# A change to a kernel

A Trainium2 kernel in raw Bass. Each change is traced through the code before it is run; then its result is given, and at the end why.

## The inputs

From the reference program:

~~~python
D_MODEL = 1024
BATCH = 1
SEQ = 2048
DEPTH = 1
ATTN_HEADS = 8
ATTN_KV_HEADS = 2
ATTN_HEAD_DIM = 64
Q_PER_KV = ATTN_HEADS // ATTN_KV_HEADS
WINDOW = 128
ATTN_BLOCK = WINDOW
ATTN_WIDTH = ATTN_HEADS * ATTN_HEAD_DIM
KV_WIDTH = ATTN_KV_HEADS * ATTN_HEAD_DIM
HGRN_HEADS = 4
HGRN_KEY_DIM = 128
HGRN_VAL_DIM = 128
HGRN_WIDTH = HGRN_HEADS * HGRN_VAL_DIM
HGRN_KEY_WIDTH = HGRN_HEADS * HGRN_KEY_DIM
HGRN_CHUNK = 32
MIX_WIDTH = ATTN_WIDTH + HGRN_WIDTH
IN_SPLITS = [ATTN_WIDTH, KV_WIDTH, KV_WIDTH, HGRN_KEY_WIDTH, HGRN_KEY_WIDTH, HGRN_WIDTH, HGRN_WIDTH]
IN_WIDTH = sum(IN_SPLITS)
N_GROUPS = 4
EXPERTS_PER_GROUP = 8
N_EXPERTS = N_GROUPS * EXPERTS_PER_GROUP
TOP_K = 2
EXPERT_FF = D_MODEL // 4
NORM_EPS = 1e-6
NEG_INF = -1e30
CHUNK = 64
N_LEFT_CHUNKS = 8
BAND = (N_LEFT_CHUNKS + 1) * CHUNK
A_HEADS = 8
A_HEAD_DIM = 64
A_WIDTH = A_HEADS * A_HEAD_DIM
REL_CLIP = 256
B_HEADS = 8
B_HEAD_DIM = 64
B_WIDTH = B_HEADS * B_HEAD_DIM
IDX_HEADS = 8
IDX_DIM = 32
def setup_inputs(seed=0):
    out = dict(first_inputs(seed))
    for name, value in second_inputs(seed + 1).items():
        if name != "x":
            out[name + "_2"] = value
    return out
def setup_inputs(seed=0):
    import zlib
    import numpy as np
    out = dict(_drawn_inputs(seed))
    spreads = {}
    factors = {'ln1_pre': 4.233,
     'ln1_post': 4.482,
     'ln2_post': 8.0,
     'attn_sinks': 3.5,
     'attn_out_norm': 5.726,
     'hgrn_lb': 8.0,
     'hgrn_out_norm': 7.426,
     'b_router_group': 8.0,
     'b_router_expert': 5.827,
     'norm_gain_2': 5.774,
     'b_merge_2': 8.0,
     'rel_bias_2': 8.0}
    for name, (base, spread) in spreads.items():
        noise = np.random.default_rng([zlib.crc32(name.encode()), seed]).standard_normal(out[name].shape)
        drawn = base * np.exp(spread * noise) if base else spread * noise
        out[name] = __import__('jax').numpy.asarray(drawn.astype(out[name].dtype))
    for name, factor in factors.items():
        out[name] = (out[name] * factor).astype(out[name].dtype)
    return out
~~~

## The kernel

This version passes the check below. Parts that the changes do not touch are left out, as marked.

~~~python
import math
from contextlib import ExitStack, contextmanager
import numpy as np
import concourse.bass as bass
from concourse import mybir
F32 = mybir.dt.float32
F32R = mybir.dt.float32r
I32 = mybir.dt.int32
U32 = mybir.dt.uint32
ALU = mybir.AluOpType
ACT = mybir.ActivationFunctionType
AX = mybir.AxisListType
P = 128
T = 2048
D = 1024
KD = D // P
NB = T // P
EPS = 1e-6
NEG = -1e30
GONE = -3e38
AH, AKV, HD = 8, 2, 64
AW, KVW = AH * HD, AKV * HD
HH, HK = 4, 128
HW_ = HH * HK
# ... lines 25 to 29 left out
CW, LEFT = 64, 8
BAND = LEFT * CW + P
CLIP = 256
BH = 8
IH, ID = 8, 32
TOPK = 256
# ... lines 36 to 42 stand in the diff
    same = (r[:, None] // CH) == (r[None, :] // CH)
    sq = np.zeros((P, 6, P), np.float32)
    sq[:, C_ID] = np.eye(P)
    sq[:, C_TRI] = same & (r[:, None] <= r[None, :])
# ... lines 47 to 52 left out
    alibi = np.where(((dist >= 0) & (dist < P))[:, None, :], -slopes[None, :, None] * dist[:, None, :], NEG).astype(np.float32)
# ... lines 54 to 74 left out
def semaphores(nc, stage):
    held = []
    def sem(name):
        held.append(nc.alloc_semaphore(f"{stage}_{name}"))
        return held[-1]
    yield sem
    nc.clear_and_free_semaphores(held)
    nc.all_engine_barrier()
def pairs(eng, n, body):
    with eng.Fori(0, n // 2 - 1) as j:
        for u in range(2):
            body(2 * j + u, u, j + 1, False)
    body(n - 2, 0, n // 2, False)
    body(n - 1, 1, n // 2, True)
def settle(g, eng):
    eng.sem_inc(g.tick, 1)
def head(v, out, x):
    return v.tensor_copy(out.bitcast(F32R), x)
def rest(v, out, x, top):
    return v.tensor_tensor(out.bitcast(F32R), x, top, ALU.subtract)
def one_pass(nc, out, lhsT, rhs, **where):
    return nc.tensor.matmul(out, lhsT.bitcast(F32R), rhs.bitcast(F32R), **where)
class Net:
    pass
def stage_modulation(nc, g):
    with ExitStack() as x:
        sb = lambda n, s, d=F32: x.enter_context(nc.sbuf_tensor(n, s, d))
        sem = x.enter_context(semaphores(nc, "modulation"))
# ... lines 103 to 108 left out
        diag = sb("ada_diag", [P, 2, KD, P])
# ... lines 110 to 113 left out
        small, wload, sig, cact, mm, used, diags, grows = map(
            sem, "small_loaded ada_w_loaded c_sigmoid c_silu mod_product mod_added diag_ready gate_rows".split())
        wload = [wload, sem("ada_w_loaded_odd")]
        CHUNKS = 6 * D // 512
# ... lines 118 to 131 left out
            def _(act):
                act.dma_start(g.win1[:], g.w_in[0].rearrange("(k p) n -> p k n", p=P)).then_inc(g.win1_loaded, 16)
                act.wait_ge(small, 16 * 7)
                nc.scalar.activation(ccol[:, 1, :], ccol[:, 0, :], ACT.Sigmoid).then_inc(sig, 1)
# ... lines 136 to 187 left out
        sb = lambda n, s, d=F32: x.enter_context(nc.sbuf_tensor(n, s, d))
        sem = x.enter_context(semaphores(nc, "project1"))
# ... lines 190 to 195 left out
        va = sb("p1_va", [P, 2, P])
# ... lines 197 to 212 left out
            def _(sp):
                for r in range(2):
                    sp.dma_start(lbr[:, r, :], g.hgrn_lb[r:r + 1, :].to_broadcast([P, HW_])).then_inc(lb_loaded, 16)
                def load(i, u, uses, last):
                    sp.wait_ge(x_free, i + 1)
                    sp.dma_start(xb[:, u, :], g.x[0, bass.ds(i * P, P), :]).then_inc(x_loaded[u], 16)
                pairs(sp, NB, load)
# ... lines 220 to 359 left out
def overlapped(eng, n, step, ring=2):
# ... lines 361 to 377 left out
        sb = lambda n, s, d=F32: x.enter_context(nc.sbuf_tensor(n, s, d))
        sem = x.enter_context(semaphores(nc, "mix"))
# ... lines 380 to 400 left out
        at = sb("m_att", [P, AW])
# ... lines 402 to 410 left out
        bank = [x.enter_context(nc.psum_tensor(f"m_bank{b}", [P, 512], F32)) for b in range(8)]
# ... lines 412 to 418 left out
        loaded, x_loaded = ([sem(f"{n}_{u}") for u in range(2)] for n in ("block_loaded", "x_loaded"))
# ... lines 420 to 657 left out
                v.sem_inc(s["loads_free"], 2)
# ... lines 659 to 726 left out
                            v.sem_inc(s["loads_free"], 1)
# ... lines 728 to 769 left out
def stage_route(nc, g):
    with ExitStack() as x:
        sb = lambda n, s, d=F32: x.enter_context(nc.sbuf_tensor(n, s, d))
        sem = x.enter_context(semaphores(nc, "route"))
# ... lines 774 to 792 left out
        consts, arg, expd, arg2, exp2, onehots, counted, routed, zeroed, scattered, tokens = map(
            sem, "consts group_arg group_exp pair_arg pair_exp onehots counted routed ids_zeroed ids_scattered token_ids".split())
        with nc.Block() as block:
            @block.sync
            def _(sp):
                sp.dma_start(ec[:], g.c_expert[:, :]).then_inc(consts, 16)
            @block.scalar
            def _(act):
                act.wait_ge(arg, 1)
                nc.scalar.activation(gt[:], gt[:], ACT.Exp).then_inc(expd, 1)
                act.wait_ge(arg2, 1)
                nc.scalar.activation(gw[:, 1, :], gw[:, 1, :], ACT.Exp).then_inc(exp2, 1)
            @block.tensor
            def _(pe):
                pe.wait_ge(onehots, 1)
                nc.tensor.matmul(pc[:], g.square[:, C_BEFORE, :], both[:], start=True, stop=True)
                nc.tensor.matmul(pt[:], g.square[:, C_ONES, :], both[:], start=True, stop=True).then_inc(counted, 1)
# ... lines 810 to 823 left out
            def _(v):
# ... lines 825 to 903 left out
                for n in range(2):
# ... lines 905 to 915 left out
                    last = V.tensor_tensor(g.route[:, :, n], rk[:, 0, :], rk[:, 1, :], ALU.add)
                    v.drain()
                v.drain().then_inc(routed, 1)
def stage_experts(nc, g):
    RING = 4
# ... lines 921 to 925 left out
        sb = lambda n, s, d=F32: x.enter_context(nc.sbuf_tensor(n, s, d))
        sem = x.enter_context(semaphores(nc, "experts"))
# ... lines 928 to 932 left out
        xT = sb("e_rowsT", [P, KD, P])
# ... lines 934 to 940 left out
        py = x.enter_context(nc.psum_tensor("e_py", [P, 2, 512], F32))
# ... lines 942 to 944 left out
        w_loaded, gathered, stored = ([sem(f"{n}_{u}") for u in range(RING)] for n in ("tile_w_loaded", "gathered", "tile_stored"))
        with nc.Block() as block:
            @block.sync
            def _(sp):
                def load(i, u, uses):
                    e = sp.value_load(g.tile_expert[0:1, bass.ds(i, 1)], min_val=0, max_val=NE - 1)
                    sp.wait_ge(s["w_free"], i + 1)
                    for n, w in enumerate((g.w_exp_gate, g.w_exp_up)):
                        sp.dma_start(wgu[:, u, :, n * FF:(n + 1) * FF], w[0, bass.ds(e, 1)].rearrange("o (k p) f -> p (o k) f", p=P)).then_inc(w_loaded[u], 16)
                    sp.dma_start(wd[:, u, :, :], g.w_exp_down[0, bass.ds(e, 1)].rearrange("o (k p) n -> p (o k) n", p=P)).then_inc(w_loaded[u], 16)
                rings(sp, load)
# ... lines 956 to 1055 left out
def stage_combine(nc, g):
    NW = BH * HD + 2 * HD + IH * ID + ID + IH
    CB = BH * HD + 2 * HD
    with ExitStack() as x:
        sb = lambda n, s, d=F32: x.enter_context(nc.sbuf_tensor(n, s, d))
        sem = x.enter_context(semaphores(nc, "combine"))
# ... lines 1062 to 1071 left out
        xT = sb("b_xT", [P, 2, KD, P])
# ... lines 1073 to 1084 left out
        loaded, gathered, stored_f, stored_t = ([sem(f"{n}_{u}") for u in range(2)] for n in ("block_loaded", "block_gathered", "front_stored", "tail_stored"))
        with nc.Block() as block:
            @block.sync
            def _(sp):
                sp.dma_start(ng[:], g.norm_gain_2[0, :].rearrange("(k p) -> p k", p=P), allow_slow_non_contiguous=True).then_inc(s["w_loaded"], 16)
                wi = g.w_in_2[0].rearrange("(k p) n -> p k n", p=P)
                sp.dma_start(w[:, :, 0:CB], wi[:, :, W2["qb"]:W2["qb"] + CB]).then_inc(s["w_loaded"], 16)
                sp.dma_start(w[:, :, CB:], wi[:, :, W2["iq"]:W2["iq"] + NW - CB]).then_inc(s["w_loaded"], 16)
                def load(i, u, uses, last):
                    sp.wait_ge(s["gather_free"], i + 1)
                    sp.dma_start(xb[:, u, :], g.x1[bass.ds(i * P, P), :]).then_inc(loaded[u], 16)
                    sp.dma_start(rope[:, u, :], g.c_rope[bass.ds(i * P, P), :]).then_inc(loaded[u], 16)
                pairs(sp, NB, load)
# ... lines 1098 to 1143 left out
            def _(act):
                def step(f, t):
# ... lines 1146 to 1155 left out
                    if t:
# ... lines 1157 to 1170 left out
                        for dst, src in ((g.xn3T.rearrange("(k p) t -> p k t", p=P)[:, :, cols], xT[:, u, :, :]),
# ... lines 1172 to 1177 left out
                            act.dma_start(dst, src).then_inc(stored_t[u], 16)
# ... lines 1179 to 1183 left out
            def _(v):
# ... lines 1185 to 1191 left out
                v.wait_ge(s["w_loaded"], 48)
                def fetch_route(i, u):
                    V.tensor_copy(rt[:, u, :], g.route[:, bass.ds(i, 1), :].rearrange("p o n -> p (o n)")).then_inc(s["route_ready"], 1)
                def step(f, t):
# ... lines 1196 to 1202 left out
                    if f:
# ... lines 1204 to 1217 left out
                        v.wait_ge(loaded[u], 32 * uses)
# ... lines 1219 to 1221 left out
                    if t:
                        i, u, uses = t
                        v.wait_ge(s["nat_ready"], i + 1)
                        for at, dh, r, c in ((0, HD, 8, 0), (CB, ID, 4, 16)):
                            q = nat[:, u, at:at + 9 * dh].rearrange("p (h d) -> p h d", d=dh)
                            lo, hi = q[:, :, 0:r], q[:, :, r:2 * r]
                            cos, sin = (rope[:, u, c + k * r:c + k * r + r].unsqueeze(1).to_broadcast([P, 9, r]) for k in range(2))
                            for n, (a_, b_) in enumerate(((lo, cos), (hi, sin), (hi, cos), (lo, sin))):
                                V.tensor_tensor(rot[:, n, :, 0:r], a_, b_, ALU.mult)
                            v.drain()
                            V.tensor_tensor(lo, rot[:, 0, :, 0:r], rot[:, 1, :, 0:r], ALU.subtract)
                            V.tensor_tensor(hi, rot[:, 2, :, 0:r], rot[:, 3, :, 0:r], ALU.add)
                            v.drain()
                        v.drain().then_inc(s["rotated"], 1)
# ... lines 1236 to 1497 stand in the diff
    PAIRS = NH // 2
    KW = BAND if banded else T
    TILES = [min(BAND // P, i + 1) if banded else i + 1 for i in range(NB)]
    WIDTHS = [[512] * (n // 4) + [P * (n % 4)] * (n % 4 > 0) for n in TILES]
    first = [0]
    for widths in WIDTHS:
        first.append(first[-1] + NH * len(widths))
    STEPS = [(i, p) for i in range(NB) for p in range(PAIRS)]
    KH = NH if banded else 1
    PIECE = 512
# ... lines 1508 to 1512 left out
    with ExitStack() as x:
        sb = lambda n, s, d=F32: x.enter_context(nc.sbuf_tensor(f"{name}_{n}", s, d))
        sem = x.enter_context(semaphores(nc, name))
        q = sb("q", [P, 2, NH, P])
        q_parts = [sb(f"q_{part}", [P, 2, NH, P]) for part in ("head", "rest")]
# ... lines 1518 to 1520 left out
        if banded:
            bias = sb("bias", [P, NH, KW])
# ... lines 1523 to 1525 left out
        else:
            bias = sb("pen", [P, 2, T])
# ... lines 1528 to 1532 left out
        L = sb("sums", [P, 2, NH])
# ... lines 1534 to 1537 left out
        const, qk, s_read, m_ready, p_ready, tp, pt_read, pv, scaled, y_ready, bias_ready, ext_stored, rows_stored = map(
            sem, "consts_loaded qk_done scores_read max_ready probs_ready probsT_done probsT_read pv_done probs_scaled gated bias_ready table_stored rows_stored".split())
        q_ready, k_head, k_ready, raw_free = map(sem, "q_parts_ready k_heads_ready k_parts_ready raw_free".split())
        q_loaded, pen_loaded, gate_loaded, stored, raw_loaded = ([sem(f"{n}_{u}") for u in range(2)] for n in ("q_loaded", "pen_loaded", "gate_loaded", "stored", "raw_loaded"))
        v_loaded = [sem(f"v_loaded_{n}") for n in range(4)]
# ... lines 1543 to 1547 left out
        with nc.Block() as block:
            @block.sync
            def _(sp):
# ... lines 1551 to 1559 left out
                def load_v(grp):
                    rows = (g.va2 if banded else g.vb)[pad + grp * 512:pad + (grp + 1) * 512, :]
# ... lines 1562 to 1592 left out
            def _(pool):
                for i in range(NB):
                    u = i % 2
                    pool.wait_ge(q_loaded[u], 32 * (i // 2 + 1))
                    if i >= 2:
                        pool.wait_ge(qk, first[i - 1])
                    settle(g, pool)
                    head(nc.gpsimd, q_parts[0][:, u, :, :], q[:, u, :, :])
                    pool.drain()
                    rest(nc.gpsimd, q_parts[1][:, u, :, :], q[:, u, :, :], q_parts[0][:, u, :, :]).then_inc(q_ready, 1)
# ... lines 1603 to 1689 left out
                def evacuate(i, p, c, m):
                    n, w = turned(i, p, c, m), WIDTHS[i][c]
                    act.wait_ge(tp, n + 1)
                    if n >= 4:
                        act.wait_ge(pv, (n - 4) // 2 + 1)
                    nc.scalar.activation(PT[:, n % 4, 0:w], bt[n % TB][:, 0:w], ACT.Copy).then_inc(pt_read, 1)
# ... lines 1696 to 1775 left out
def stage_output(nc, g):
    with ExitStack() as x:
        sb = lambda n, s, d=F32: x.enter_context(nc.sbuf_tensor(n, s, d))
        sem = x.enter_context(semaphores(nc, "output"))
# ... lines 1780 to 1791 left out
        w_loaded, half_ready, br, br_read, merged, out_done, out_read, res, ssq, msq, rs, freed, front_free = map(
            sem, "w_loaded half_ready branch_done branch_read merged out_done out_read residual sum_squares mean_square rs_ready loads_free front_free".split())
        loaded, x_loaded, stored = ([sem(f"{n}_{u}") for u in range(2)] for n in ("loaded", "x_loaded", "stored"))
        with nc.Block() as block:
            @block.sync
            def _(sp):
                sp.dma_start(fg[:], g.final_norm_gain_2.rearrange("(o n) -> o n", o=1).to_broadcast([P, D])).then_inc(w_loaded, 16)
                def load(i, u, uses, last):
                    sp.wait_ge(front_free, i + 1)
                    cols = bass.ds(i * P, P)
                    for n, src in enumerate((g.yaT, g.ybT)):
                        sp.dma_start(y[:, u, n, :, :], src.rearrange("(k p) t -> p k t", p=P)[:, :, cols]).then_inc(loaded[u], 16)
                    sp.dma_start(gz[:, u, :, :], g.gzT.rearrange("(k p) t -> p k t", p=P)[:, :, cols]).then_inc(loaded[u], 16)
                    sp.wait_ge(freed, i + 1)
                    sp.dma_start(xb[:, u, :], g.x2[cols, :]).then_inc(x_loaded[u], 16)
                pairs(sp, NB, load)
# ... lines 1808 to 1822 left out
            def _(pe):
# ... lines 1824 to 1826 left out
                def branches(i, u, uses):
                    pe.wait_ge(loaded[u], 48 * uses)
                    for n in range(2):
                        for m in range(2):
                            pe.wait_ge(br_read, 4 * i + 2 * n + m + 1)
                            for c in range(4):
                                for k in range(4):
                                    at = (4 * m + c) * P
# ... lines 1835 to 1849 left out
            def _(act):
                for u in range(2):
                    act.sem_inc(stored[u], 16)
                def step(f, t):
                    if t:
                        i, u, uses = t
                        act.wait_ge(res, 3 * i + 2)
                        nc.scalar.activation(junk[:], r[:, u, :], ACT.Square, accum_out=sm[:, 0:1]).then_inc(ssq, 1)
                        act.wait_ge(res, 3 * i + 3)
                        act.dma_start(g.out[0, bass.ds(i * P, P), :], r[:, u, :]).then_inc(stored[u], 16)
# ... lines 1860 to 1863 left out
            def _(v):
                V = nc.vector
                v.sem_inc(freed, 2)
                v.sem_inc(front_free, 2)
                v.wait_ge(w_loaded, 16)
                def step(f, t):
                    if f:
                        i, u, uses = f
                        for n in range(2):
                            for m in range(2):
                                v.wait_ge(br, 4 * i + 2 * n + m + 1)
                                ks = slice(4 * m, 4 * m + 4)
# ... lines 1876 to 1878 left out
                    if t:
# ... lines 1880 to 1885 left out
                        v.drain().then_inc(freed, 1)
# ... lines 1887 to 1891 left out
                overlapped(v, NB, step)
_INS = ["x", "c", "ln1_pre", "ln1_post", "ln2_pre", "ln2_post", "w_ada", "b_ada", "w_in", "attn_sinks", "attn_out_norm",
        "hgrn_lb", "hgrn_out_norm", "w_out", "w_router_group", "b_router_group", "w_router_expert", "b_router_expert",
# ... lines 1895 to 1901 stand in the diff
        sb = lambda n, s, d=F32: x.enter_context(nc.sbuf_tensor(n, s, d))
        g.square = sb("square", [P, 6, P])
        g.scale = sb("norm_scale", [P, 2, KD])
        g.shift = sb("norm_shift", [P, 2, KD])
        g.gate = sb("gate_rows", [P, 2, D])
        g.tick = x.enter_context(nc.semaphore("tick"))
        g.win1_loaded = x.enter_context(nc.semaphore("win1_loaded"))
        with nc.sbuf_tensor("win1", [P, KD, IN1], F32) as g.win1:
# ... lines 1910 to 1912 left out
        g.route = sb("route", [P, NB, 4], I32)
        g.tile_expert = sb("tile_expert", [P, NT], I32)
        stage_mix(nc, g)
# ... lines 1916 to 1925 stand in the diff
        g.w_last = sb("w_last", [P, KD, D])
        stage_attend(nc, g, False)
        stage_output(nc, g)
# ... lines 1929 to 1948 left out
~~~

## The check

Each version is built for the chip and then run in the instruction-level simulator with its race detector on. The run must end, and the outputs must be finite and agree with the reference within bounds. A version can fail by a data race, a semaphore race, a deadlock, NaN or inf, wrong values, a read of memory that it has not written, or a refusal by the build. The simulator fills memory that was never written with NaN and refuses most reads of bytes that still belong to an earlier tile.

## Change 1, to the kernel above

~~~diff
--- before.py
+++ after.py
@@ -36,7 +36,6 @@
 ROPE = 24
 W2 = dict(qa=0, ka=512, va=1024, ga=1536, qb=2048, kb=2560, vb=2624, gb=2688, iq=3200, ik=3456, iw=3488, za=3496, zb=4520)
 IN2 = 5544
-NA = 5 * 512
 C_ID, C_TRI, C_AFTER, C_BEFORE, C_ONES, C_CHUNK = range(6)
 def shape_constants():
     r = np.arange(P)
@@ -1236,262 +1235,259 @@
                         v.sem_inc(s["gather_free"], 1)
                 fetch_route(0, 0)
                 overlapped(v, NB, step)
-GROUPS = T // 512
-def growing(eng, unit, body):
-    for q in range(GROUPS):
-        start = 4 * unit * (q * (q + 1) // 2)
-        with eng.Fori(0, 2) as j:
-            for u in range(2):
-                body(4 * q + 2 * j + u, u, 2 * q + j + 1, start + (2 * j + u) * (unit * (q + 1)), q)
-def stage_index_scores(nc, g):
+LATE = [(name, W2[name] + c * P, c) for name, n in (("qa", 4), ("ka", 4), ("va", 4), ("ga", 4), ("gb", 4), ("za", 8), ("zb", 8)) for c in range(n)]
+def stage_late(nc, g):
+    TG = T // 512
+    UNITS = [(t, c) for t in range(TG) for c in range(len(LATE))]
+    BLOCKS = list(range(2, NB))
+    WIDE = [P * (i + 1) for i in BLOCKS]
+    AT = [sum(WIDE[:b]) for b in range(len(BLOCKS) + 1)]
+    CHUNKS = [[512] * (n // 512) + [n % 512] * (n % 512 > 0) for n in WIDE]
+    DOTS = [(b, h, c) for b in range(len(BLOCKS)) for h in range(IH) for c in range(len(CHUNKS[b]))]
+    FIRST = [sum(IH * len(w) for w in CHUNKS[:b]) for b in range(len(BLOCKS) + 1)]
+    DB, RB, WB, OB = 6, 6, 4, 4
+    NBL = len(BLOCKS)
+    def program():
+        order, credit, dots = [], 0.0, 0
+        for n, (t, c) in enumerate(UNITS):
+            natural = LATE[c][0] == "va"
+            for m in range(4 * KD if natural else KD):
+                order.append(("product", n, m))
+                if n >= 2:
+                    credit += 0.375 if natural else 1.5
+                while credit >= 1.0 and dots < len(DOTS):
+                    order.append(("dot", dots, 0))
+                    dots, credit = dots + 1, credit - 1.0
+            order.append(("end", n, 0))
+        return order
+    ORDER = program()
     with ExitStack() as x:
         sb = lambda n, s, d=F32: x.enter_context(nc.sbuf_tensor(n, s, d))
-        sem = x.enter_context(semaphores(nc, "index_scores"))
-        ik = sb("i_k", [P, T])
-        iq = sb("i_q", [P, 2, IH, P])
-        qs = sb("i_q_parts", [P, 2, IH, P])
-        ks = sb("i_k_parts", [P, T])
-        iw = sb("i_w", [P, 2, IH])
-        caus = sb("i_causal", [P, 2, 4 * P])
-        rel = sb("i_relu", [P, 4, 512])
-        sc = sb("i_score", [P, 2, T])
-        pl = [x.enter_context(nc.psum_tensor(f"i_logits{n}", [P, 512], F32)) for n in range(8)]
-        k_loaded, parts, dot, relu, acc, freed, sc_free = map(sem, "ik_loaded parts_ready dots_done relu_done accumulated loads_free score_free".split())
-        loaded, stored = ([sem(f"{n}_{u}") for u in range(2)] for n in ("iq_loaded", "score_stored"))
+        sem = x.enter_context(semaphores(nc, "late"))
+        xT = sb("l_xT", [P, 2, KD, 512])
+        w = sb("l_w", [P, WB, KD, P])
+        out = sb("l_out", [P, OB, 512])
+        bm = sb("l_bmerge", [P, 2 * KD])
+        ks = sb("l_k_parts", [P, T])
+        iq = sb("l_q", [P, 2, IH, P])
+        qs = sb("l_q_parts", [P, 2, IH, P])
+        iw = sb("l_iw", [P, NB, IH])
+        diag = sb("l_diagonal", [P, 2, P])
+        rel = sb("l_relu", [P, RB, 512])
+        sc = sb("l_score", [P, AT[-1]])
+        work = sb("l_work", [P, 2, T])
+        ik, tie, rank = work[:, 0, :], work[:, 0, :], work[:, 1, :]
+        bit, least, trial, enough = (sb(f"l_{n}", [P, NBL], I32) for n in ("bit", "least", "trial", "enough"))
+        count, floor = (sb(f"l_{n}", [P, NBL]) for n in ("count", "floor"))
+        pd = [x.enter_context(nc.psum_tensor(f"l_dot{n}", [P, 512], F32)) for n in range(DB)]
+        pu = [x.enter_context(nc.psum_tensor(f"l_unit{n}", [P, 512], F32)) for n in range(2)]
+        (bm_loaded, iw_loaded, mask_loaded, k_loaded, k_head, k_ready, q_head, q_ready, dot, relu, acc, done, read, zeroed, zero_stored, pen_ready, pen_stored) = map(
+            sem, ("bmerge_loaded iw_loaded mask_loaded ik_loaded k_head k_parts_ready q_head q_parts_ready dot_done relu_done accumulated "
+                  "unit_done unit_read zeroed zero_stored penalty_ready penalty_stored").split())
+        xT_loaded, q_loaded = ([sem(f"{n}_{u}") for u in range(2)] for n in ("xT_loaded", "iq_loaded"))
+        w_loaded = [sem(f"w_loaded_{u}") for u in range(WB)]
+        stored = [sem(f"stored_{u}") for u in range(OB)]
+        wi = g.w_in_2[0].rearrange("(k p) n -> p k n", p=P)
+        score = lambda b: sc[:, AT[b]:AT[b + 1]]
         with nc.Block() as block:
             @block.sync
             def _(sp):
-                wi = g.w_in_2[0].rearrange("(k p) n -> p k n", p=P)
+                def load_w(n):
+                    at = LATE[UNITS[n][1]][1]
+                    sp.dma_start(w[:, n % WB, :, :], wi[:, :, at:at + P]).then_inc(w_loaded[n % WB], 16)
+                def load_x(t):
+                    sp.dma_start(xT[:, t % 2, :, :], g.xn3T.rearrange("(k p) t -> p k t", p=P)[:, :, t * 512:(t + 1) * 512]).then_inc(xT_loaded[t % 2], 16)
+                load_w(0)
+                load_x(0)
+                for n in range(1, WB):
+                    load_w(n)
+                load_x(1)
+                for n, (t, c) in enumerate(UNITS):
+                    if n + WB < len(UNITS):
+                        sp.wait_ge(done, n + 1)
+                        load_w(n + WB)
+                        if c == len(LATE) - 1 and t + 2 < TG:
+                            load_x(t + 2)
+                    sp.wait_ge(read, n + 1)
+                    o, (name, _, cc) = out[:, n % OB, :], LATE[c]
+                    cols = slice(t * 512, (t + 1) * 512)
+                    rows = slice(cc * P, (cc + 1) * P)
+                    if name == "va":
+                        sp.dma_start(g.va2[LEFT * CW + t * 512:LEFT * CW + (t + 1) * 512, rows].rearrange("(b p) n -> p b n", p=P),
+                                     o.rearrange("p (b n) -> p b n", b=4)).then_inc(stored[n % OB], 16)
+                    elif name == "ka":
+                        sp.dma_start(g.ka2T[rows, LEFT * CW + t * 512:LEFT * CW + (t + 1) * 512], o).then_inc(stored[n % OB], 16)
+                    else:
+                        dst = {"qa": g.qa2T, "ga": g.sgaT, "gb": g.sgbT, "za": g.gzT, "zb": g.gzT[D:2 * D, :]}[name]
+                        sp.dma_start(dst[rows, cols], o).then_inc(stored[n % OB], 16)
+                for u in range(OB):
+                    sp.wait_ge(stored[u], 16 * (len(UNITS) // OB))
+            @block.gpsimd
+            def _(pool):
                 for n in range(4):
-                    sp.dma_start(ik[n * ID:(n + 1) * ID, :], g.ikT[:, :]).then_inc(k_loaded, 16)
-                def load(i, u, uses, at, q):
-                    sp.wait_ge(freed, i + 1)
+                    pool.dma_start(ik[n * ID:(n + 1) * ID, :], g.ikT[:, :]).then_inc(k_loaded, 16)
+                def load_q(b):
                     for n in range(4):
-                        sp.dma_start(iq[n * ID:(n + 1) * ID, u, :, :], g.iqT.rearrange("(h d) t -> d h t", d=ID)[:, :, bass.ds(i * P, P)]).then_inc(loaded[u], 16)
-                    sp.dma_start(iw[:, u, :], g.iw[bass.ds(i * P, P), :]).then_inc(loaded[u], 16)
-                    sp.dma_start(caus[:, u, :], g.c_causal[bass.ds(i - 4 * q, 1), :, :].rearrange("o p n -> p (o n)")).then_inc(loaded[u], 16)
-                growing(sp, IH, load)
-                sp.dma_start(g.w_late[:, :, 0:2048], wi[:, :, 0:2048]).then_inc(g.w_late_loaded, 16)
-                sp.dma_start(g.w_late[:, :, 2048:NA], wi[:, :, W2["gb"]:W2["gb"] + 512]).then_inc(g.w_late_loaded, 16)
+                        pool.dma_start(iq[n * ID:(n + 1) * ID, b % 2, :, :],
+                                       g.iqT.rearrange("(h d) t -> d h t", d=ID)[:, :, BLOCKS[b] * P:(BLOCKS[b] + 1) * P]).then_inc(q_loaded[b % 2], 16)
+                load_q(0)
+                load_q(1)
+                pool.dma_start(diag[:, 1, :], g.c_causal[0, :, 0:P]).then_inc(mask_loaded, 16)
+                nc.gpsimd.memset(diag[:, 0, :], 0.0).then_inc(zeroed, 1)
+                nc.gpsimd.memset(rank, 0.0).then_inc(zeroed, 1)
+                pool.wait_ge(zeroed, 2)
+                pool.wait_ge(mask_loaded, 16)
+                zeros = rank.rearrange("p (c t) -> p c t", c=4)
+                pool.dma_start(g.ka2T.rearrange("(c p) t -> p c t", p=P)[:, :, 0:LEFT * CW], zeros).then_inc(zero_stored, 16)
+                pool.dma_start(g.va2[0:LEFT * CW, :].rearrange("(c p) n -> p c n", p=P), zeros).then_inc(zero_stored, 16)
+                pool.dma_start(g.pen[0:P, 0:P], diag[:, 1, :]).then_inc(zero_stored, 16)
+                pool.dma_start(g.pen[P:2 * P, 0:2 * P].rearrange("p (a n) -> p a n", a=2), diag[:]).then_inc(zero_stored, 16)
+                for b in range(NBL):
+                    pool.wait_ge(q_head, b + 1)
+                    part = qs[64:P, b % 2, :, :]
+                    nc.gpsimd.tensor_tensor(part.bitcast(F32R), iq[64:P, b % 2, :, :], part, ALU.subtract).then_inc(q_ready, 1)
+                    if b + 2 < NBL:
+                        pool.wait_ge(q_ready, b + 1)
+                        load_q(b + 2)
+                for b in range(NBL):
+                    pool.wait_ge(pen_ready, b + 1)
+                    i = BLOCKS[b]
+                    pool.dma_start(g.pen[i * P:(i + 1) * P, 0:WIDE[b]], score(b)).then_inc(pen_stored, 16)
+                pool.wait_ge(pen_stored, 16 * NBL)
             @block.tensor
             def _(pe):
-                pe.wait_ge(parts, 1)
-                def body(i, u, uses, at, q):
-                    pe.wait_ge(parts, i + 2)
-                    for h in range(IH):
-                        for c in range(q + 1):
-                            n = h * (q + 1) + c
-                            pe.wait_ge(relu, at + n + 1)
-                            one_pass(nc, pl[n % 8][:, :], qs[:, u, h, :], ks[:, c * 512:(c + 1) * 512], start=True, stop=True).then_inc(dot, 1)
-                growing(pe, IH, body)
+                def product(n, m):
+                    t, c = UNITS[n]
+                    if m == 0:
+                        pe.wait_ge(w_loaded[n % WB], 16 * (n // WB + 1))
+                        if c == 0:
+                            pe.wait_ge(xT_loaded[t % 2], 16 * (t // 2 + 1))
+                        if n >= 2:
+                            pe.wait_ge(read, n - 1)
+                    k = m % KD
+                    if LATE[c][0] == "va":
+                        j = m // KD
+                        mm = nc.tensor.matmul(pu[n % 2][:, j * P:(j + 1) * P], xT[:, t % 2, k, j * P:(j + 1) * P], w[:, n % WB, k, :], start=(k == 0), stop=(k == KD - 1))
+                        if m == 4 * KD - 1:
+                            mm.then_inc(done, 1)
+                    else:
+                        mm = nc.tensor.matmul(pu[n % 2][:, :], w[:, n % WB, k, :], xT[:, t % 2, k, :], start=(k == 0), stop=(k == KD - 1))
+                        if m == KD - 1:
+                            mm.then_inc(done, 1)
+                def index_dot(d):
+                    b, h, c = DOTS[d]
+                    if h == 0 and c == 0:
+                        pe.wait_ge(q_ready, b + 1)
+                    if d == 0:
+                        pe.wait_ge(k_ready, 1)
+                    if d >= DB:
+                        pe.wait_ge(relu, d - DB + 1)
+                    n = CHUNKS[b][c]
+                    one_pass(nc, pd[d % DB][:, 0:n], qs[:, b % 2, h, :], ks[:, c * 512:c * 512 + n], start=True, stop=True).then_inc(dot, 1)
+                for kind, n, m in ORDER:
+                    if kind == "product":
+                        product(n, m)
+                    elif kind == "dot":
+                        index_dot(n)
             @block.scalar
             def _(act):
-                def body(i, u, uses, at, q):
-                    for n in range(IH * (q + 1)):
-                        act.wait_ge(dot, at + n + 1)
-                        act.wait_ge(acc, at + n + 1)
-                        nc.scalar.activation(rel[:, n % 4, :], pl[n % 8][:, :], ACT.Relu).then_inc(relu, 1)
-                growing(act, IH, body)
-            @block.vector
-            def _(v):
-                v.sem_inc(freed, 2)
-                v.sem_inc(relu, 8)
-                v.sem_inc(acc, 4)
-                v.sem_inc(sc_free, 2)
-                V = nc.vector
-                v.wait_ge(k_loaded, 64)
-                head(V, ks[:], ik[:])
-                v.drain()
-                for n in (1, 3):
-                    rest(V, ks[n * ID:(n + 1) * ID, :], ik[n * ID:(n + 1) * ID, :], ks[n * ID:(n + 1) * ID, :])
-                v.drain().then_inc(parts, 1)
-                def body(i, u, uses, at, q):
-                    v.wait_ge(loaded[u], 96 * uses)
-                    head(V, qs[:, u, :, :], iq[:, u, :, :])
-                    v.drain()
-                    rest(V, qs[64:P, u, :, :], iq[64:P, u, :, :], qs[64:P, u, :, :])
-                    v.drain().then_inc(parts, 1)
-                    v.wait_ge(sc_free, i + 1)
-                    for h in range(IH):
-                        for c in range(q + 1):
-                            cols = sc[:, u, c * 512:(c + 1) * 512]
-                            n = h * (q + 1) + c
-                            v.wait_ge(relu, at + n + 9)
-                            if h:
-                                nc.vector.scalar_tensor_tensor(out=cols, in0=rel[:, n % 4, :], scalar=iw[:, u, h:h + 1], in1=cols,
-                                                               op0=ALU.mult, op1=ALU.add).then_inc(acc, 1)
-                            else:
-                                nc.vector.tensor_scalar(cols, rel[:, n % 4, :], iw[:, u, h:h + 1], None, ALU.mult).then_inc(acc, 1)
-                        v.drain()
-                    nc.vector.tensor_tensor(cols, cols, caus[:, u, :], ALU.add)
-                    v.drain().then_inc(freed, 1)
-                growing(v, IH, body)
-            @block.gpsimd
-            def _(pool):
-                def body(i, u, uses, at, q):
-                    pool.wait_ge(freed, i + 3)
-                    settle(g, pool)
-                    n = 512 * (q + 1)
-                    pool.dma_start(g.score[bass.ds(i * P, P), 0:n], sc[:, u, 0:n]).then_inc(stored[u], 16)
-                    pool.wait_ge(stored[u], 16 * uses)
-                    pool.sem_inc(sc_free, 1)
-                growing(pool, IH, body)
-def stage_select(nc, g):
-    with ExitStack() as x:
-        sb = lambda n, s, d=F32: x.enter_context(nc.sbuf_tensor(n, s, d))
-        sem = x.enter_context(semaphores(nc, "select"))
-        w = g.w_late
-        xT = sb("s_xT", [P, 2, KD, P])
-        out = sb("s_out", [P, 2, NA])
-        bm = sb("s_bmerge", [P, 2 * KD])
-        score = [sb(f"s_score{u}", [P, 4, 512 * (GROUPS - 1 + u)]) for u in range(2)]
-        work = sb("s_work", [P, 2, T])
-        tie, rank = work[:, 0, :], work[:, 1, :]
-        bit = sb("s_bit", [P, 4], I32)
-        least = sb("s_least", [P, 4], I32)
-        trial = sb("s_trial", [P, 4], I32)
-        enough = sb("s_enough", [P, 4], I32)
-        count = sb("s_count", [P, 4])
-        floor = sb("s_floor", [P, 4])
-        bank = [x.enter_context(nc.psum_tensor(f"s_bank{n}", [P, 512], F32)) for n in range(8)]
-        w1_loaded, w2_loaded, done, read, pen_ready, pen_stored, zeroed, zero_stored = map(
-            sem, "w1_loaded w2_loaded group_done group_read penalty_ready penalty_stored zeroed zero_stored".split())
-        sc_loaded, xT_loaded, stored = ([sem(f"{n}_{u}") for u in range(2)] for n in ("score_loaded", "xT_loaded", "stored"))
-        wi = g.w_in_2[0].rearrange("(k p) n -> p k n", p=P)
-        with nc.Block() as block:
-            @block.sync
-            def _(sp):
-                sp.dma_start(bm[:], g.b_merge_2[0].rearrange("a (k p) -> p (a k)", p=P), allow_slow_non_contiguous=True).then_inc(w1_loaded, 16)
-                def load(before, groups):
-                    def body(i, u, uses, last):
-                        sp.wait_ge(done, 10 + before + groups * (i - 1))
-                        sp.dma_start(xT[:, u, :, :], g.xn3T.rearrange("(k p) t -> p k t", p=P)[:, :, bass.ds(i * P, P)]).then_inc(xT_loaded[u], 16)
-                    return body
-                pairs(sp, NB, load(0, 5))
-                sp.wait_ge(done, 10 + 5 * NB)
-                sp.dma_start(w[:, :, 0:2048], wi[:, :, W2["za"]:IN2]).then_inc(w2_loaded, 16)
-                pairs(sp, NB, load(5 * NB, 4))
-            @block.tensor
-            def _(pe):
-                pe.sem_inc(done, 10)
-                pe.sem_inc(read, 5)
-                pe.wait_ge(g.w_late_loaded, 32)
-                pe.wait_ge(w1_loaded, 16)
-                def body(i, u, uses, last):
-                    pe.wait_ge(xT_loaded[u], 16 * uses)
-                    for q in range(5):
-                        pe.wait_ge(read, 5 * i + q + 1)
-                        b = bank[q]
-                        for c in range(4) if q != 2 else (None,):
-                            for k in range(KD):
-                                if c is not None:
-                                    at = q * 512 + c * P
-                                    mm = nc.tensor.matmul(b[:, c * P:(c + 1) * P], w[:, k, at:at + P], xT[:, u, k, :], start=(k == 0), stop=(k == KD - 1))
-                                else:
-                                    mm = nc.tensor.matmul(b[:, :], xT[:, u, k, :], w[:, k, q * 512:(q + 1) * 512], start=(k == 0), stop=(k == KD - 1))
-                        mm.then_inc(done, 1)
-                pairs(pe, NB, body)
-                pe.wait_ge(w2_loaded, 16)
-                pe.wait_ge(read, 5 * NB + 5)
-                def body2(i, u, uses, last):
-                    pe.wait_ge(xT_loaded[u], 16 * uses + 16 * NB // 2)
-                    for q in range(4):
-                        pe.wait_ge(read, 5 * NB + 4 * i + q + 2)
-                        for c in range(4):
-                            for k in range(KD):
-                                at = (q * 4 + c) * P
-                                mm = nc.tensor.matmul(bank[q][:, c * P:(c + 1) * P], w[:, k, at:at + P], xT[:, u, k, :], start=(k == 0), stop=(k == KD - 1))
-                        mm.then_inc(done, 1)
-                pairs(pe, NB, body2)
-            @block.scalar
-            def _(act):
-                zeros = out[:, 0, :]
-                act.wait_ge(zeroed, 1)
-                act.dma_start(g.ka2T.rearrange("(c p) t -> p c t", p=P)[:, :, 0:LEFT * CW], zeros[:, 0:2048].rearrange("p (c t) -> p c t", c=4)).then_inc(zero_stored, 16)
-                act.dma_start(g.va2[0:LEFT * CW, :].rearrange("(c p) n -> p c n", p=P), zeros[:, 0:2048].rearrange("p (c t) -> p c t", c=4)).then_inc(zero_stored, 16)
-                act.wait_ge(zero_stored, 32)
-                for u in range(2):
-                    act.sem_inc(stored[u], 80)
-                def body(i, u, uses, last):
-                    act.wait_ge(stored[u], 80 * uses)
-                    for q, (f, scale) in enumerate(((ACT.Copy, HD ** -0.5), (ACT.Copy, 1.0), (ACT.Copy, 1.0), (ACT.Silu, 1.0), (ACT.Silu, 1.0))):
-                        act.wait_ge(done, 10 + 5 * i + q + 1)
-                        nc.scalar.activation(out[:, u, q * 512:(q + 1) * 512], bank[q][:, :], f, scale=scale).then_inc(read, 1)
-                    act.wait_ge(read, 5 * i + 10)
-                    cut = lambda q: out[:, u, q * 512:(q + 1) * 512].rearrange("p (c t) -> p c t", c=4)
-                    act.dma_start(g.qa2T.rearrange("(c p) t -> p c t", p=P)[:, :, bass.ds(i * P, P)], cut(0)).then_inc(stored[u], 16)
-                    act.dma_start(g.ka2T.rearrange("(c p) t -> p c t", p=P)[:, :, bass.ds(i * P + LEFT * CW, P)], cut(1)).then_inc(stored[u], 16)
-                    act.dma_start(g.va2[bass.ds(i * P + LEFT * CW, P), :], out[:, u, 1024:1536]).then_inc(stored[u], 16)
-                    act.dma_start(g.sgaT.rearrange("(c p) t -> p c t", p=P)[:, :, bass.ds(i * P, P)], cut(3)).then_inc(stored[u], 16)
-                    act.dma_start(g.sgbT.rearrange("(c p) t -> p c t", p=P)[:, :, bass.ds(i * P, P)], cut(4)).then_inc(stored[u], 16)
-                pairs(act, NB, body)
-                def body2(i, u, uses, last):
-                    act.wait_ge(stored[u], 80 * (NB // 2 + 1) + 16 * (uses - 1))
-                    for q in range(4):
-                        act.wait_ge(done, 10 + 5 * NB + 4 * i + q + 1)
-                        for c in range(4):
-                            n = 4 * q + c
-                            mm = nc.scalar.activation(out[:, u, n * P:(n + 1) * P], bank[q][:, c * P:(c + 1) * P], ACT.Sigmoid, bias=bm[:, n:n + 1])
-                        mm.then_inc(read, 1)
-                    act.wait_ge(read, 5 * NB + 5 + 4 * i + 4)
-                    act.dma_start(g.gzT.rearrange("(c p) t -> p c t", p=P)[:, :, bass.ds(i * P, P)], out[:, u, 0:2048].rearrange("p (c t) -> p c t", c=16)).then_inc(stored[u], 16)
-                pairs(act, NB, body2)
-                for u in range(2):
-                    act.wait_ge(stored[u], 80 * (NB // 2 + 1) + 16 * (NB // 2))
-            @block.gpsimd
-            def _(pool):
-                def load(q):
-                    n = 512 * (q + 1)
-                    pool.dma_start(score[q % 2][:, :, 0:n], g.score[q * 512:(q + 1) * 512, 0:n].rearrange("(b p) n -> p b n", p=P)).then_inc(sc_loaded[q % 2], 16)
-                load(0)
-                load(1)
-                for q in range(GROUPS):
-                    n = 512 * (q + 1)
-                    for b in range(4):
-                        pool.wait_ge(pen_ready, 4 * q + b + 1)
-                        pool.dma_start(g.pen[(4 * q + b) * P:(4 * q + b + 1) * P, 0:n], score[q % 2][:, b, 0:n]).then_inc(pen_stored, 16)
-                    pool.wait_ge(pen_stored, 64 * (q + 1))
-                    if q + 2 < GROUPS:
-                        load(q + 2)
+                act.dma_start(iw[:], g.iw.rearrange("(b p) h -> p b h", p=P)).then_inc(iw_loaded, 16)
+                act.dma_start(bm[:], g.b_merge_2[0].rearrange("a (k p) -> p (a k)", p=P), allow_slow_non_contiguous=True).then_inc(bm_loaded, 16)
+                def q_heads(b):
+                    act.wait_ge(q_loaded[b % 2], 64 * (b // 2 + 1))
+                    if b >= 2:
+                        act.wait_ge(dot, FIRST[b - 1])
+                    nc.scalar.activation(qs[:, b % 2, :, :].bitcast(F32R), iq[:, b % 2, :, :], ACT.Copy).then_inc(q_head, 1)
+                def positive(d):
+                    b, h, c = DOTS[d]
+                    n = CHUNKS[b][c]
+                    act.wait_ge(dot, d + 1)
+                    if d >= RB:
+                        act.wait_ge(acc, d - RB + 1)
+                    nc.scalar.activation(rel[:, d % RB, 0:n], pd[d % DB][:, 0:n], ACT.Relu).then_inc(relu, 1)
+                    if d + 1 == FIRST[b + 1] and b + 2 < NBL:
+                        q_heads(b + 2)
+                def evacuate(n):
+                    name, _, cc = LATE[UNITS[n][1]]
+                    act.wait_ge(done, n + 1)
+                    if n >= OB:
+                        act.wait_ge(stored[n % OB], 16 * (n // OB))
+                    o = out[:, n % OB, :]
+                    if name in ("za", "zb"):
+                        if n < len(LATE):
+                            act.wait_ge(bm_loaded, 16)
+                        col = cc + (KD if name == "zb" else 0)
+                        nc.scalar.activation(o, pu[n % 2][:, :], ACT.Sigmoid, bias=bm[:, col:col + 1]).then_inc(read, 1)
+                    elif name in ("ga", "gb"):
+                        nc.scalar.activation(o, pu[n % 2][:, :], ACT.Silu).then_inc(read, 1)
+                    else:
+                        nc.scalar.activation(o, pu[n % 2][:, :], ACT.Copy, scale=HD ** -0.5 if name == "qa" else 1.0).then_inc(read, 1)
+                act.wait_ge(k_loaded, 64)
+                nc.scalar.activation(ks[:].bitcast(F32R), ik, ACT.Copy).then_inc(k_head, 1)
+                q_heads(0)
+                q_heads(1)
+                for kind, n, m in ORDER:
+                    if kind == "dot":
+                        positive(n)
+                    elif kind == "end":
+                        evacuate(n)
             @block.vector
             def _(v):
                 V = nc.vector
-                V.memset(out[:, 0, :], 0.0).then_inc(zeroed, 1)
-                for q in range(GROUPS):
-                    n = 512 * (q + 1)
-                    s = score[q % 2]
-                    v.wait_ge(sc_loaded[q % 2], 16 * (q // 2 + 1))
-                    def count_from(at_least, op=ALU.is_ge):
-                        for b in range(4):
-                            unread = work[:, b // 2, :].bitcast(mybir.dt.bfloat16)[:, b % 2 * T:b % 2 * T + n]
-                            V.tensor_scalar(unread, s[:, b, 0:n], at_least(b), None, op, ALU.add, accum_out=count[:, b:b + 1])
+                v.wait_ge(k_head, 1)
+                for n in (1, 3):
+                    part = slice(n * ID, (n + 1) * ID)
+                    rest(V, ks[part, :], ik[part, :], ks[part, :])
+                v.drain().then_inc(k_ready, 1)
+                v.wait_ge(iw_loaded, 16)
+                v.wait_ge(mask_loaded, 16)
+                for d, (b, h, c) in enumerate(DOTS):
+                    n = CHUNKS[b][c]
+                    cols = sc[:, AT[b] + c * 512:AT[b] + c * 512 + n]
+                    gain = iw[:, BLOCKS[b], h:h + 1]
+                    v.wait_ge(relu, d + 1)
+                    if h:
+                        V.scalar_tensor_tensor(out=cols, in0=rel[:, d % RB, 0:n], scalar=gain, in1=cols, op0=ALU.mult, op1=ALU.add).then_inc(acc, 1)
+                    else:
+                        V.tensor_scalar(cols, rel[:, d % RB, 0:n], gain, None, ALU.mult).then_inc(acc, 1)
+                    if c == len(CHUNKS[b]) - 1:
                         v.drain()
-                    V.memset(bit[:], 1 << 30)
-                    count_from(lambda b: 0.0)
-                    V.tensor_scalar(least[:], count[:], float(TOPK), -1.0, ALU.is_lt, ALU.mult)
-                    v.drain()
-                    with v.Fori(0, 31):
-                        V.tensor_tensor(trial[:], least[:], bit[:], ALU.bitwise_xor)
-                        v.drain()
-                        V.tensor_scalar(bit[:], bit[:], 1, None, ALU.logical_shift_right)
-                        count_from(lambda b: trial[:, b:b + 1].bitcast(F32))
-                        V.tensor_scalar(enough[:], count[:], float(TOPK), None, ALU.is_ge)
-                        v.drain()
-                        V.copy_predicated(least[:], enough[:], trial[:])
-                        v.drain()
-                    V.tensor_scalar(floor[:], least[:].bitcast(F32), 0.9 * NEG, None, ALU.max)
-                    count_from(lambda b: least[:, b:b + 1].bitcast(F32), ALU.is_gt)
-                    for b in range(4):
-                        row = s[:, b, 0:n]
-                        V.tensor_scalar(tie[:, 0:n], row, least[:, b:b + 1].bitcast(F32), None, ALU.is_equal)
-                        v.drain()
-                        V.tensor_tensor_scan(rank[:, 0:n], tie[:, 0:n], tie[:, 0:n], count[:, b:b + 1], ALU.add, ALU.bypass)
-                        v.drain()
-                        V.scalar_tensor_tensor(out=rank[:, 0:n], in0=rank[:, 0:n], scalar=float(TOPK), in1=tie[:, 0:n], op0=ALU.is_gt, op1=ALU.mult)
-                        v.drain()
-                        V.scalar_tensor_tensor(out=row, in0=row, scalar=floor[:, b:b + 1], in1=rank[:, 0:n], op0=ALU.is_lt, op1=ALU.max)
-                        v.drain()
-                        V.tensor_scalar(row, row, NEG, None, ALU.mult).then_inc(pen_ready, 1)
+                        if h == IH - 1:
+                            last = sc[:, AT[b + 1] - P:AT[b + 1]]
+                            V.tensor_tensor(last, last, diag[:, 1, :], ALU.add)
+                v.drain()
+                def count_from(at_least, op=ALU.is_ge):
+                    for b in range(NBL):
+                        unread = work[:, b // 2 % 2, :].bitcast(mybir.dt.bfloat16)[:, b % 2 * T:b % 2 * T + WIDE[b]]
+                        V.tensor_scalar(unread, score(b), at_least(b), None, op, ALU.add, accum_out=count[:, b:b + 1])
+                    v.drain()
+                v.wait_ge(zero_stored, 64)
+                V.memset(bit[:], 1 << 30)
+                count_from(lambda b: 0.0)
+                V.tensor_scalar(least[:], count[:], float(TOPK), -1.0, ALU.is_lt, ALU.mult)
+                v.drain()
+                with v.Fori(0, 31):
+                    V.tensor_tensor(trial[:], least[:], bit[:], ALU.bitwise_xor)
+                    v.drain()
+                    V.tensor_scalar(bit[:], bit[:], 1, None, ALU.logical_shift_right)
+                    count_from(lambda b: trial[:, b:b + 1].bitcast(F32))
+                    V.tensor_scalar(enough[:], count[:], float(TOPK), None, ALU.is_ge)
+                    v.drain()
+                    V.copy_predicated(least[:], enough[:], trial[:])
+                    v.drain()
+                V.tensor_scalar(floor[:], least[:].bitcast(F32), 0.9 * NEG, None, ALU.max)
+                count_from(lambda b: least[:, b:b + 1].bitcast(F32), ALU.is_gt)
+                for b in range(NBL):
+                    row, n = score(b), WIDE[b]
+                    V.tensor_scalar(tie[:, 0:n], row, least[:, b:b + 1].bitcast(F32), None, ALU.is_equal)
+                    v.drain()
+                    V.tensor_tensor_scan(rank[:, 0:n], tie[:, 0:n], tie[:, 0:n], count[:, b:b + 1], ALU.add, ALU.bypass)
+                    v.drain()
+                    V.scalar_tensor_tensor(out=rank[:, 0:n], in0=rank[:, 0:n], scalar=float(TOPK), in1=tie[:, 0:n], op0=ALU.is_gt, op1=ALU.mult)
+                    v.drain()
+                    V.scalar_tensor_tensor(out=row, in0=row, scalar=floor[:, b:b + 1], in1=rank[:, 0:n], op0=ALU.is_lt, op1=ALU.max)
+                    v.drain()
+                    V.tensor_scalar(row, row, NEG, None, ALU.mult).then_inc(pen_ready, 1)
 def stage_attend(nc, g, banded):
     name = "banded" if banded else "sparse"
     NH = 8
@@ -1895,7 +1891,7 @@
         "w_exp_gate", "w_exp_up", "w_exp_down", "norm_gain_2", "w_in_2", "b_merge_2", "rel_bias_2", "w_branch_a_2",
         "w_branch_b_2", "w_out_2", "final_norm_gain_2"]
 _SCRATCH = dict(qaT=(AW, T), kaT=(KVW, P + T), va=(P + T, KVW), hg5=(T, 5, HW_), x1=(T, D), xn2=(T, D), ids=((NT * P, 1), I32), ys=(NT * P, D), x2=(T, D), xn3T=(D, T), qbT=(BH * HD, T), kbT=(HD, T),
-                iqT=(IH * ID, T), ikT=(ID, T), vb=(T, HD), iw=(T, IH), score=(T, T), pen=(T, T),
+                iqT=(IH * ID, T), ikT=(ID, T), vb=(T, HD), iw=(T, IH), pen=(T, T),
                 qa2T=(512, T), ka2T=(512, LEFT * CW + T), va2=(LEFT * CW + T, 512), sgaT=(512, T), sgbT=(512, T), gzT=(2 * D, T), rel_ext=(8, BAND + P), rel_rows=(P, 8, BAND + P), yaT=(512, T), ybT=(512, T))
 def build(nc, g):
     with ExitStack() as x:
@@ -1916,10 +1912,7 @@
         stage_route(nc, g)
         stage_experts(nc, g)
         stage_combine(nc, g)
-        g.w_late_loaded = x.enter_context(nc.semaphore("w_late_loaded"))
-        with nc.sbuf_tensor("w_late", [P, KD, NA], F32) as g.w_late:
-            stage_index_scores(nc, g)
-            stage_select(nc, g)
+        stage_late(nc, g)
         stage_attend(nc, g, True)
         g.w_out_loaded = x.enter_context(nc.semaphore("w_out_loaded"))
         g.w_branches = sb("w_branches", [P, 2, 4, D])
~~~

### Trace

1. Hunks in order.
- `NA` goes.
- `GROUPS`, `growing`, `stage_index_scores` and `stage_select` go. `stage_late` comes with its SBUF tensors, six `pd` and two `pu` PSUM banks, and new semaphores.
- `_SCRATCH` loses `score`.
- `build` drops `w_late` and `w_late_loaded` and calls `stage_late`.

2. Space. Bytes per partition: xT 32768, w 16384, out 8192, bm 64, ks 8192, iq 8192, qs 8192, iw 512, diag 1024, rel 12288. For `sc`, AT[-1] = 128·(3+…+16) = 17024 columns, 68096 bytes. Then work 16384 and six small tensors of 56 bytes, 336. The sum is 180624. The printed globals (square 3072, scale and shift 128, gate 8192, route 256, tile_expert small) give about 192500. The Trainium skill's SBUF page puts the usable size near 208 KiB, 212992, so roughly 20 KB remains. PSUM uses 6 + 2 = 8 banks, exactly all of them.

3. Unit counts. LATE has 5·4 + 2·8 = 36 entries and UNITS 144. DOTS has 8·(1+1+4·2+4·3+4·4) = 304. Credit per unit is 12 (8·1.5 or 32·0.375), so 304 dots are placed after about 26 units. None is left over. The final wait is `16 * (len(UNITS) // OB)` = 576, and each slot gets 36 stores.

4. Weight and xT rings. Load n+4 waits `done` ≥ n+1, meaning unit n has finished with slot n%4. PE unit 4 waits w_loaded[0] ≥ 32. `load_x(2)` is issued at n=35 after done ≥ 36, when all t=0 products are finished. PE at t=2 waits xT_loaded[0] ≥ 32. Can increments mix on one semaphore? No: each reload follows products that waited for the previous load.

5. `out` and `pu`. Unit 4's evacuation waits stored[0] ≥ 16; unit 143 waits stored[3] ≥ 560, which is 35 stores. PE at n=2 waits read ≥ 1, so bank 0 has been read. At n=143 it waits read ≥ 142, which covers unit 141 on bank 1. For `va`, four groups share one bank but each ends at k=7 before the next `start`; the has_written clearing affects only finished sums. Dots interleaved between them use other banks.

6. Dot rings. Dot 6 waits relu ≥ 1; dot 303 waits relu ≥ 298, the reader of dot 297 in the same bank. ACT at d=6 waits acc ≥ 1 before overwriting rel slot 0. Both rings are closed by `relu` and `acc`.

7. Can PE, ACT, Pool and SP form a cycle? PE and ACT both walk ORDER. Before PE issues product n it needs evacuation n-2, which lies earlier in ORDER. ACT's evacuation needs stored n-4, which SP issues after done and read of earlier units. For q: q_heads(0) and (1) come first. At the end of block b, ACT runs q_heads(b+2), which needs load_q(b+2), issued after q_ready ≥ b+1. Pool reaches that from q_head ≥ b+1 alone, and PE block b+1 already has its head. Vector needs only k_ready, iw, mask and relu. No cycle appears.

8. `qs` and `iq` contents. ACT writes all 128 partitions of qs; Pool subtracts on 64..127 after q_head. PE waits q_ready ≥ b+1, which is transitive over q_head. Rewriting slot 0 for b=2 waits dot ≥ FIRST[1], which is 8, all of block 0. `load_q(b+2)` overwrites iq only after both readers signalled. Pool reads SBUF only, so its operands are legal. ACT writes F32R through a Copy; both one_pass operands carry F32R writers.

9. The aliases in `work`. Row 0 is `ik`: four DMAs, k_loaded ≥ 64, ACT reads it, then Vector's `rest` reads it and drains. Vector first writes row 0 in count_from, much later. ACT's read is ordered by `v.wait_ge(k_head, 1)`. Row 1 is the zeros source: Pool memsets, waits zeroed ≥ 2, and two DMAs read it. Vector's first write follows `v.wait_ge(zero_stored, 64)`, which covers all four DMAs, the two pen writes from diag included.

10. Score accumulation. Block 2 has one chunk of 384; block 15 has four of 512. Each h ends in a drain before the next reads cols. After h=7 and its drain, `last` = the final 128 columns gets diag[:,1]. `c_causal[0, :, 0:P]` was the mask for a block whose diagonal starts at column 0 of its 512 group, so it is the diagonal block's mask. The closing drain precedes counting.

11. Blocks 0 and 1. At most 256 keys exist and TOPK is 256, so all keys that the mask admits are kept. pen[0:128, 0:128] gets the diagonal mask, and rows 128..255 get zeros and then the diagonal mask. Both are right.

12. pen width. Previously 512·(q+1) columns were written; now P·(i+1). Does the sparse stage read more? TILES is i+1 and WIDTHS sums to 128·(i+1), matching exactly. The pen load itself lies in left-out lines. On the printed lines no read goes beyond the written width.

13. `count_from` runs b = 0..13 but its discarded output has four places: b=0, 4, 8 and 12 all write work[:,0] at bf16 offset 0, with no drain between. Is that a race? b=0 writes 384 elements and b=4 writes 896 over them, both on Vector. Nothing reads the bytes. The vector page says a next op does not start until the pipe empties, yet denies read-after-write safety; it states no hazard for write-after-write. Three instructions stand between the two, and the engine is strict FIFO. The last value is irrelevant, and the drain after the loop orders it before `tie` and `rank`. It stays a residual risk with the race detector. Bounds: 2048 + 2048 = 4096 bf16, the whole row. count columns are distinct per b.

14. Search loop. `bit` is shifted after the drain behind trial; count, enough and least each have drains. The 14-column shapes agree. The final loop drains around tie, rank and row; pen_ready is on the last row write and Pool's DMA waits for it, then pen_stored ≥ 224. That range is disjoint from the zero_stored rows.

15. Output targets. ka2T and va2 get pads [0:512] from zeros and data from 512. The `va` layout, j blocks of 128 tokens by cc columns, matches `(b p) n -> p b n`. gzT for zb takes rows from D, with bias column cc+8. The qa scale is retained. The q, k, v, gate and z destinations are all covered.

16. Removed names. `score`, `w_late`, `GROUPS`, `growing` and `NA` have no remaining use in the printed lines.

17. Weighing. No certain fault was met. The undrained reuse of the discarded count areas, step 13, is the main doubt, followed by the unseen pen load width. The riskiest new access is Vector's first write over `ik` and the zeros in `work`, closed by `v.wait_ge(zero_stored, 64)` together with the k_head wait and drain. The forecast is that the version passes.

Verdict before the run: it passes the check (chance of passing: 73 in 100).

### Result

The version failed with a data race.

~~~text
RaceCondition: Single-core race (core 0)
WRITE(l_work) without proper synchronization with prior op WRITE(l_work) which is DVE instruction #2958, but this WRITE is only synchronized with DVE instructions through #2956.
Prior Instruction I-10428 : DVE TensorScalarPtr out=[dt.bfloat16@l_work_set:[[8192, 128], [1, 384]], dt.float32@l_count_set:[[14, 128], [1, 1]]] in=[dt.float32@l_score_set:[[17024, 128], [1, 384]], 0] op0=AluOpType.is_ge reverse0=False op1=AluOpType.add reverse1=False apply_transpose=False is_tensor_scalar_addr=False is_scalar_tensor_tensor=False is_tensor_tensor_scan=False negate_second_output=False 
Current Instruction I-10432 : DVE TensorScalarPtr out=[dt.bfloat16@l_work_set:[[8192, 128], [1, 896]], dt.float32@l_count_set+4:[[14, 128], [1, 1]]] in=[dt.float32@l_score_set+2304:[[17024, 128], [1, 896]], 0] op0=AluOpType.is_ge reverse0=False op1=AluOpType.add reverse1=False apply_transpose=False is_tensor_scalar_addr=False is_scalar_tensor_tensor=False is_tensor_tensor_scan=False negate_second_output=False 
~~~

## Trying a fix

Step 13 found this: I-10428 is b=0 (384 elements) and I-10432 is b=4 (896, score offset 2304), both into `work` offset 0. The second is synchronized only through #2956, short of #2958. A drain must precede each reuse of the four areas.

~~~diff
--- before.py
+++ after.py
@@ -1461,4 +1461,6 @@
                         unread = work[:, b // 2 % 2, :].bitcast(mybir.dt.bfloat16)[:, b % 2 * T:b % 2 * T + WIDE[b]]
                         V.tensor_scalar(unread, score(b), at_least(b), None, op, ALU.add, accum_out=count[:, b:b + 1])
+                        if b % 4 == 3:
+                            v.drain()
                     v.drain()
                 v.wait_ge(zero_stored, 64)
~~~

Drains after b=3, 7 and 11 separate every pair of blocks that share an area, and the closing drain separates successive calls, also across the turns of the `Fori`. No tensor, semaphore or count changes, so space and waits stay as traced. The remaining risk is a fault that the race hid, such as the sparse stage's pen load in left-out lines or a wrong value, so a pass is likely but not sure. Chance of passing: 86 in 100.

The patched version passed the check.

The run confirms that the three extra drains close the race and that no further fault shows in the check; it was not run on a chip. The patch really orders the writes, though by the code no output depended on their order. The code shows no other place to mend. The forecast's doubt about the pen load rested on left-out lines.

## Why change 1 failed

The deciding rule comes from the message: a later Vector write to bytes that an earlier Vector instruction wrote needs synchronization, and queue order does not count.

In the kernel before the change the loop was `range(4)`, with four distinct places and a drain after it, so no place was reused undrained.

By the code, only the checker objects. No instruction reads the discarded values, the `count` columns are distinct, and a drain precedes the later use as `tie` and `rank`. Either write order gives the same result; that is not run on a chip.

The trace in hindsight. Step 13 had the exact pair and left it as "a residual risk". It leaned on strict FIFO, three instructions in between, dead bytes and its own reading that the page "states no hazard for write-after-write".

Those arguments bear on whether values go wrong, but the check also fails a Vector overwrite of the same memory that is not synchronized with the earlier Vector write. The same step quoted the page's DRAIN sentence without its qualification that a next op that is not held starts earlier.

Step 17's "No certain fault was met" and its forecast of a pass fall with step 13. Step 7 also misnames Vector's waits: Vector waits for `k_head` and itself signals `k_ready`, and it later waits for `zero_stored`; this did not cause the failure. The space sum of 180624 bytes, the 304 dots and the unit counts hold on recount.

To carry over. When a loop over a ring of discard buffers is lengthened, count the distinct places against the trips between drains. For this race detector, put a drain or another synchronization between two Vector writes to the same bytes, even if nobody reads them.
